# A change to a kernel

A Trainium2 kernel in Tile for eight cores. Each change is traced through the code before it is run; then its result is given, and at the end why.

## The inputs

From the reference program:

~~~python
D_MODEL = 1024
BATCH = 1
SEQ = 256
DEPTH = 2
HEAD_DIM = 64
H_A = 4
H_B = 4
H_C = 8
D_MIX = (H_A + H_B + H_C) * HEAD_DIM
IDX_HEADS = 8
IDX_DIM = 64
TOPK_MAX = 256
DILATIONS = ((128, 1), (512, 4), (2048, 16))
Q_BLOCK = 128
D_FF = 2816
N_MOD = 9
IN_COLS = 3 * D_MIX + IDX_HEADS * IDX_DIM + IDX_DIM + IDX_HEADS
EPS = 1e-6
kernel_name = 'hybrid_dsa_stickbreak_dilated_macaron_adaln'
_drawn_inputs = setup_float32
def setup_float32(seed: int = 0) -> dict:
    key = jax.random.key(0)
    ks = jax.random.split(key, 24)
    f32 = jnp.float32
    L, D = DEPTH, D_MODEL
    def nrm(k, shape, scale):
        return jax.random.normal(k, shape, f32) * scale
    def gain(k, shape):
        return 1.0 + 0.05 * jax.random.normal(k, shape, f32)
    return {
        'x': nrm(ks[0], (BATCH, SEQ, D), 1.0),
        'c': nrm(ks[1], (BATCH, D), 1.0),
        'w_ada': nrm(ks[2], (L, D, N_MOD * D), 0.5 * D ** -0.5),
        'b_ada': nrm(ks[3], (L, N_MOD * D), 0.02),
        'norm_ffn1': gain(ks[4], (L, D)),
        'w_gate1': nrm(ks[5], (L, D, D_FF), D ** -0.5),
        'w_up1': nrm(ks[6], (L, D, D_FF), D ** -0.5),
        'w_down1': nrm(ks[7], (L, D_FF, D), D_FF ** -0.5),
        'norm_mix': gain(ks[8], (L, D)),
        'w_in': nrm(ks[9], (L, D, IN_COLS), D ** -0.5),
        'qn_a': gain(ks[10], (L, HEAD_DIM)),
        'kn_a': gain(ks[11], (L, HEAD_DIM)),
        'qn_c': gain(ks[12], (L, HEAD_DIM)),
        'kn_c': gain(ks[13], (L, HEAD_DIM)),
        'g_out': gain(ks[14], (L, D_MIX)),
        'w_out': nrm(ks[15], (L, D_MIX, D), D_MIX ** -0.5),
        'norm_ffn2': gain(ks[16], (L, D)),
        'w_gate2': nrm(ks[17], (L, D, D_FF), D ** -0.5),
        'w_up2': nrm(ks[18], (L, D, D_FF), D ** -0.5),
        'w_down2': nrm(ks[19], (L, D_FF, D), D_FF ** -0.5),
    }
def setup_float32(seed=0):
    import zlib
    import numpy as np
    out = dict(_drawn_inputs(seed))
    spreads = {}
    factors = {'norm_ffn1': 3.479,
     'qn_a': 6.543,
     'kn_a': 7.548,
     'qn_c': 5.5,
     'kn_c': 6.939,
     'norm_ffn2': 4.286}
    for name, (base, spread) in spreads.items():
        noise = np.random.default_rng([zlib.crc32(name.encode()), seed]).standard_normal(out[name].shape)
        drawn = base * np.exp(spread * noise) if base else spread * noise
        out[name] = jnp.asarray(drawn.astype(out[name].dtype))
    for name, factor in factors.items():
        out[name] = (out[name] * factor).astype(out[name].dtype)
    return out
def setup_inputs():
    return {k: jnp.asarray(v).astype(jnp.bfloat16) for k, v in setup_float32(0).items()}
~~~

## The kernel

This version passes the check below. Parts that the changes do not touch are left out, as marked.

~~~python
import contextlib
import numpy as np
import concourse.bass as bass
from concourse import mybir
BF = mybir.dt.bfloat16
H16 = mybir.dt.float16
F32 = mybir.dt.float32
I32 = mybir.dt.int32
ALU = mybir.AluOpType
ACT = mybir.ActivationFunctionType
AX = mybir.AxisListType
GROUPS = [list(range(8))]
# ... lines 13 to 15 left out
EPS = 1e-6
# ... lines 17 to 33 left out
def _consts():
    slopes = np.exp2(-8.0 * np.arange(1, 13, dtype=np.float32) / 12).astype(np.float32)
    i = np.arange(12)
    sa, sc = slopes[i % 3 == 2], slopes[i % 3 != 2]
    T = np.arange(256)
    dist = (T[:, None] - T[None, :])
    causal = dist >= 0
# ... lines 41 to 49 stand in the diff
    def split(b):
        b = np.maximum(b, -60000.0)
        hi = b.astype(np.float16)
        return np.stack([hi, (b - hi.astype(np.float32)).astype(np.float16)], axis=-2)
    ba = np.zeros((8, 128, 256), np.float32)
    bc = np.zeros((8, 128, 384), np.float32)
    cnt = (dist <= 128) * 1 + (dist % 4 == 0) * 1 + (dist % 16 == 0) * 1
    cnt = np.where(causal, cnt, 0)
    lc = np.where(cnt > 0, np.log(np.maximum(cnt, 1)), NEG).astype(np.float32)
    for r in range(8):
        h = r % 2
        full = np.where(causal, -sa[r // 2] * dist, NEG).astype(np.float32)
        ba[r] = full[h * 128:(h + 1) * 128]
        full = np.where(cnt > 0, -sc[r] * dist, 0).astype(np.float32) + lc
        bc[r, :, 0:128] = full[0:128, 0:128]
        bc[r, :, 128:384] = full[128:256]
# ... lines 66 to 78 left out
def _body(tc, ins, out):
    nc = tc.nc
    cn = {k: nc.inline_tensor(v, name="c_" + k) for k, v in _consts().items()}
    with contextlib.ExitStack() as es:
        pool = es.enter_context(tc.sbuf_pool(name="sb", bufs=1))
        rot = es.enter_context(tc.sbuf_pool(name="rot", bufs=1))
        ps = es.enter_context(tc.psum_pool(name="ps", bufs=1))
        def mm_tile(shape, dt=F32, name="mm"):
            return ps.tile(shape, dt, name=name, tag="mm", bufs=6)
        def sm_tile(shape, dt=F32, name="sm"):
            return ps.tile(shape, dt, name=name, tag="sm", bufs=2)
        def tmp(shape, dt, name, bufs=1):
            return rot.tile(shape, dt, name=name, tag=name, bufs=bufs)
        def mm(*a, **k):
            return nc.tensor.matmul(*a, **k)
# ... lines 94 to 96 left out
        def start(dst, src, after=None):
# ... lines 98 to 115 left out
        def load_const(name, shape, src, dt):
            t = pool.tile(shape, dt, name=name)
            dma(t[:], src)
            return t
# ... lines 120 to 126 left out
        def table(fn):
            nc.scalar.activation(scr2[:], scr[:], fn)
# ... lines 129 to 134 left out
        ident16 = pool.tile([128, 128], H16, name="ident16")
        identb = pool.tile([128, 128], BF, name="identb")
        identf = pool.tile([128, 128], F32, name="identf")
# ... lines 138 to 165 left out
        def load_in(l, part):
            w = ins["w_in"][l]
            ti, th = win[l]
# ... lines 169 to 172 left out
            else:
                dma(ti[:, :, 576:648], w[:, 1280:1352].rearrange("(j p) f -> p j f", p=128))
                dma(ti[:, :, 512:576], w[:, bass.ds(hd * 64 + 1608, 64)].rearrange("(j p) f -> p j f", p=128))
                for dst, off, idx in ((0, 0, hd), (64, 2120, pid), (128, 256, hd), (192, 2632, pid),
                                      (256, 512, hd), (320, 1864, hd), (384, 3144, pid), (448, 1352, hd)):
                    dma(th[:, :, dst:dst + 64], w[:, bass.ds(idx * 64 + off, 64)].rearrange("(j p) f -> p j f", p=128))
        def load_out(l):
            t = pool.tile([128, 12, 128], BF, name=f"wo{l}")
# ... lines 181 to 184 left out
        gu, wd, win, wo = {}, {}, {}, {}
        gu[0, 1] = load_gu(0, 1)
        issue(3)
        pid = nc.partition_id()
        hf = pid % 2
        hd = pid // 2
        wd[0, 1] = load_down(0, 1)
        load_ada(0, 2, 5)
# ... lines 193 to 199 stand in the diff
        nc.vector.memset(phalf[:], -0.5)
# ... lines 201 to 206 stand in the diff
            t = mm_tile([128, 512], name="warm")
            for i in range(n):
                mm(t[:], lhsT=ident16[:], rhs=wz[:], start=True, stop=True)
        def exchange(dst, src, stream, **kw):
            with tc.collective(replica_groups=GROUPS, shared_outs=[dst], sems=1, stream=stream) as cc:
                (recv,) = cc.sems
                inc = cc.remote_dma_broadcast_einops(dst, src, remote_sem=recv, **kw)
                cc.wait_inc(recv, inc, acquire=[dst])
        def gather(dst, src, stream):
            exchange(dst, src, stream, repeat="R p f -> S p R f")
        def a2a(dst, src, stream):
            exchange(dst, src, stream, rearrange="R p S f -> S p R f")
        md = {l: pool.tile([128, 9], F32, name=f"md{l}") for l in range(2)}
        gain = {l: pool.tile([128, 3], F32, name=f"gain{l}") for l in range(2)}
        gates = {l: pool.tile([128, 3], F32, name=f"gate{l}") for l in range(2)}
        mods_mm = []
        def mods_send(l, ms, name):
            nm = len(ms)
            p = sm_tile([128, nm, 8], name="pm" + name)
            for i, m in enumerate(ms):
                for b in range(8):
                    x = mm(p[:, i, b:b + 1], lhsT=ada[l][:, m * 1024 + b * 128:m * 1024 + b * 128 + 128], rhs=cond[:], start=True, stop=True)
            mods_mm.append(x)
            ms_ = pool.tile([128, 8, nm], F32, name="ms" + name)
            nc.scalar.copy(ms_[:], p[:].rearrange("p m b -> p b m"))
            mr = pool.tile([128, 8, nm], F32, name="mr" + name)
            a2a(mr[:], ms_[:], "M")
            return mr
        def mods_recv(l, mr, nm, name, spans):
            red = pool.tile([128, nm], F32, name="red" + name)
            first = nc.vector.tensor_reduce(out=red[:], in_=mr[:].rearrange("p r m -> p m r"), axis=AX.X, op=ALU.add)
# ... lines 238 to 242 left out
        def gain_cols(l, s0, s1):
            nc.vector.scalar_tensor_tensor(out=gain[l][:, s0:s1], in0=md[l][:, 3 * s0 + 1:3 * s1 - 1:3], scalar=1.0,
                                           in1=colt[:, 18 + 2 * s0 + l:17 + 2 * s1 + l:2], op0=ALU.add, op1=ALU.mult)
# ... lines 246 to 267 left out
        def x_first(l, s, h):
            pay = col_pay()
            sq = tmp([128, 128], BF, "sq", 2)
            nc.scalar.activation(sq[:], xT[h][:], ACT.Square)
            nc.vector.tensor_scalar(out=pay[:, 0:128], in0=xT[h][:], scalar1=gain[l][:, s:s + 1], scalar2=None, op0=ALU.mult)
            nc.vector.tensor_copy(pay[:, 128:130], md[l][:, 3 * s:3 * s + 1].to_broadcast([128, 2]))
            return pay, sq
        def x_send(ctx, h, rcv):
            pay, sq = ctx
            st = sm_tile([128, 1], name="st")
            mm(st[:], lhsT=sq[:], rhs=cst[:], start=True, stop=True)
            x = nc.vector.tensor_scalar(out=pay[:, 130:132].bitcast(F32), in0=st[:], scalar1=EPS / 8, scalar2=None, op0=ALU.add)
            gather(rcv[:, h].bitcast(I32), pay[:].bitcast(I32), "AB"[h])
            return x
        sh = {}
        def shift_cols(l):
            p = pool.tile([128, 2], H16, name=f"shp{l}")
            nc.vector.tensor_copy(p[:], md[l][:, 3:4].to_broadcast([128, 2]))
            sh[l] = pool.tile([128, 8, 2], H16, name=f"sh{l}")
            gather(sh[l][:].bitcast(I32), p[:].bitcast(I32), "M")
        def new_rcv(l, s):
# ... lines 289 to 295 stand in the diff
            rb = [None, None]
            def r_first(h):
                ms = tmp([128, 1], F32, "msf", 2)
                nc.vector.tensor_reduce(out=ms[:], in_=rcv[:, h, :, 130:132].bitcast(F32).rearrange("p k c -> p c k"), axis=AX.X, op=ALU.add)
                rc = tmp([128, 1], F32, "rcf", 2)
                nc.gpsimd.tensor_tensor(out=rc[:], in0=ms[:], in1=phalf[:, 0:1], op=ALU.pow)
                return rc
            pend = []
            def block(h, b, rc=None, mid=None):
                o, n = MB[b]
                p = mm_tile([128, 2, 129], name="pgu")
                first = None
                for q, w in enumerate((wg, wu)):
# ... lines 309 to 313 left out
                if rc is not None:
                    rp = sm_tile([128, 128], name="rp")
# ... lines 316 to 318 left out
                bc = tmp([128, 2], F32, "bcol", 3)
# ... lines 320 to 331 left out
            def flush():
                if pend:
                    pend.pop()()
# ... lines 335 to 348 left out
            def finish(h, rs):
# ... lines 350 to 360 left out
                nl, ns, nr = nxt
                box = []
                def a():
                    acc = mm_tile([128, 128], name="acc")
                    for k in range(8):
                        mm(acc[:], lhsT=ident16[:], rhs=rs[:, k, :], start=(k == 0), stop=(k == 7))
                    residual(acc[:], l, s, h)
                    box.append(x_first(nl, ns, h))
                def b():
                    return x_send(box[0], h, nr)
                return a, b
            rc = r_first(0)
            issue(loads[0], block(0, 0, rc))
            prev[0]()
            block(0, 1, None, lambda: issue(loads[1], prev[1]()))
            block(0, 2)
# ... lines 377 to 384 stand in the diff
            block(1, 0, rc)
            block(1, 1)
            if post:
# ... lines 388 to 473 stand in the diff
            ki2 = tmp([128, 256], H16, "ki2")
# ... lines 475 to 560 stand in the diff
            def wdiag(hh, eng):
# ... lines 562 to 572 stand in the diff
                for g in range(2):
                    for q in range(2):
                        ksrc = (ki2 if q == 0 else KK)[64 * q:64 * q + 64, :]
# ... lines 576 to 597 stand in the diff
                    m8 = tmp([128, 8], F32, "m8", 2)
                    nc.vector.max(out=m8[:], in_=wk[:])
                    yield m8
                    if it < 7:
                        nwk = tmp([128, 256], F32, "wk", 2)
                        nc.vector.match_replace(out=nwk[:], in_to_replace=m8[:], in_values=wk[:], imm_value=-3.0e38)
                        wk = nwk
                        yield None
            tk = topk()
            def step(n):
                r = None
# ... lines 609 to 650 stand in the diff
            sto = tmp([128, 4], F32, "sto")
            pbt = mm_tile([128, 2, 128], H16, name="pbt")
            for b in range(2):
                nc.tensor.transpose(pbt[:, b, :], ab[:, b * 128:(b + 1) * 128], ident16[:])
            ptb = tmp([128, 2, 128], H16, "ptb")
            nc.scalar.copy(ptb[:], pbt[:])
            pob = mm_tile([128, 192], name="pob")
            for b in range(2):
                mm(pob[64:128, 0:128], lhsT=V[:, b, 64:128], rhs=ptb[:, b, :], start=(b == 0), stop=(b == 1))
            pobq = sm_tile([128, 64], name="pobq")
            for b in range(2):
# ... lines 662 to 692 stand in the diff
            mm(poc[:, 0:128], lhsT=V[:, 0, 128:192], rhs=ptc[:, 0, :], start=True, stop=True)
            for b in range(2):
                mm(poc[:, 128:256], lhsT=V[:, b, 128:192], rhs=ptc[:, 1 + b, :], start=(b == 0), stop=(b == 1))
            pocq = sm_tile([128, 2, 64], name="pocq")
# ... lines 697 to 712 stand in the diff
            rlb = sm_tile([128, 64], name="rlb")
            for t in range(2):
# ... lines 715 to 727 stand in the diff
            for b in range(2):
                mm(poaq[:], lhsT=pta[b][:], rhs=V[:, b, 0:64], start=(b == 0), stop=(b == 1))
            poa = mm_tile([128, 64], name="poa")
            for t in range(2):
                for b in range(2):
                    mm(poa[64 * t:64 * t + 64, :], lhsT=V[:, b, 0:64], rhs=pta[b][:, 64 * t:64 * t + 64], start=(b == 0), stop=(b == 1))
            pay2 = tmp([128, 68], H16, "pay2")
            nc.scalar.activation(sqo[:], poaq[:], ACT.Square, scale=rls[:, 3:4], accum_out=sto[:, 3:4])
            nc.vector.scalar_tensor_tensor(out=pay2[:, 0:64], in0=poa[:], scalar=gcol[:, 2 + l:3 + l], in1=rlbs[:], op0=ALU.mult, op1=ALU.mult)
            nc.vector.scalar_tensor_tensor(out=pay2[:, 64:68].bitcast(F32), in0=sto[:, 3:4].to_broadcast([128, 2]), scalar=EPS / 4,
                                           in1=hmask[:], op0=ALU.add, op1=ALU.mult)
            od = pool.tile([128, 8, 68], H16, name=f"od{l}", tag="od")
# ... lines 740 to 749 stand in the diff
            pyc = [mm_tile([128, 128], name="pyc") for _ in range(2)]
            pyb = [mm_tile([128, 128], name="pyb") for _ in range(2)]
            pya = [mm_tile([128, 128], name="pya") for _ in range(2)]
            nc.vector.tensor_reduce(out=so[:, 0:4], in_=oc[:, :, 256:264].bitcast(F32).rearrange("p k c -> p c k"), axis=AX.X, op=ALU.add)
            rsqrt(ro[:, 0:4], so[:, 0:4], 4)
            def heads_cb(h):
                for k in range(8):
                    mm(pyc[h][:], lhsT=oc[0:64, k, hs[h]], rhs=wo[l][0:64, k, :], start=(k == 0), stop=(k == 7))
                    if k % 2 == 0:
                        mm(pyb[h][:], lhsT=oc[64:128, k + h, 0:128], rhs=wo[l][64:128, 4 + k // 2, :], start=(k == 0), stop=(k == 6))
            def heads_a(h):
                for kk in range(4):
                    for t in range(2):
                        w = wo[l][0:64, 8 + kk, :] if t == 0 else wo[l][64:128, kk, :]
                        x = mm(pya[h][64 * t:64 * t + 64, :], lhsT=od[64 * t:64 * t + 64, 2 * kk + h, 0:64], rhs=w, start=(kk == 0), stop=(kk == 3))
                return x
            def scale_cb(h):
                nc.scalar.mul(y3[h][:, 0, :], pyc[h][:], ro[:, h:h + 1])
                nc.vector.tensor_scalar(out=y3[h][:, 1, :], in0=pyb[h][:], scalar1=ro[:, 2 + h:3 + h], scalar2=None, op0=ALU.mult)
            pyt = [None, None]
            def join(h, gs):
                for g in gs:
# ... lines 772 to 786 stand in the diff
            join(1, (2,))
            residual(pyt[0][:], l, 1, 0)
            c0 = x_first(nxt[0], nxt[1], 0)
            residual(pyt[1][:], l, 1, 1)
            x_send(c0, 0, nxt[2])
            c1 = x_first(nxt[0], nxt[1], 1)
            table(ACT.Silu)
            issue(loads2, x_send(c1, 1, nxt[2]))
            warm(2)
        mods_recv(0, mra, 2, "a", ((0, 2),))
        gain_cols(0, 0, 1)
        rcv = new_rcv(0, 0)
        for h in range(2):
            nc.vector.tensor_scalar(out=pay0[h][:, 0:128], in0=xT[h][:], scalar1=gain[0][:, 0:1], scalar2=None, op0=ALU.mult)
            x = nc.vector.tensor_copy(pay0[h][:, 128:130], md[0][:, 0:1].to_broadcast([128, 2]))
            x = x_send((pay0[h], sq0[h]), h, rcv)
# ... lines 803 to 806 left out
        gcol = pool.tile([128, 4], F32, name="gcol")
        gam = pool.tile([128, 2], F32, name="gam")
        for dst, off, idx in ((0, 512, pid), (64, 256, hd)):
            nc.scalar.dma_start(out=rows[32:34, dst:dst + 64], in_=ins["g_out"][:, bass.ds(idx * 64 + off, 64)])
        for dst in (0, 64):
# ... lines 812 to 815 left out
        def hook0():
# ... lines 817 to 819 left out
            def post():
# ... lines 821 to 828 left out
            return post
        def hook0b():
            mrd = mods_send(0, [5, 6, 7, 8], "d")
            def post():
# ... lines 833 to 835 left out
            return post
        mrc = []
        def hook1a():
            mrc.append(mods_send(1, list(range(9)), "c"))
        def hook1():
            mods_recv(1, mrc[0], 9, "c", ((0, 9),))
            shift_cols(1)
            gain_cols(1, 0, 3)
            gate_cols(1, 0, 3)
# ... lines 845 to 853 stand in the diff
                maskb = load_const("maskb", [128, 256], cn["maskb"][bass.ds(hf, 1)].rearrange("o p f -> (o p) f"), H16)
                biasc = load_const("biasc", [128, 2, 384], cn["biasc"][bass.ds(pid, 1)].rearrange("o p s f -> (o p) s f"), H16)
                biasa = load_const("biasa", [128, 2, 256], cn["biasa"][bass.ds(pid, 1)].rearrange("o p s f -> (o p) s f"), H16)
                load_ada(0, 5, 7)
                load_ada(0, 7, 9)
                ada[1] = pool.tile([128, 9216], BF, name="ada1")
# ... lines 860 to 864 left out
                n1 = len(todo)
                gu[1, 1] = load_gu(1, 1)
                wd[1, 1] = load_down(1, 1)
                win[1] = alloc_in(1)
                load_in(1, 1)
                load_in(1, 0)
                wo[1] = load_out(1)
            else:
                gu[1, 2] = load_gu(1, 2)
# ... lines 874 to 880 stand in the diff
            else:
                end = ffn(1, 2, 2, rcv2, None, nop)
                end[0]()
~~~

## The check

Each version is built for the chip and then run in the instruction-level simulator with its race detector on. The run must end, and the outputs must be finite and agree with the reference within bounds. A version can fail by a data race, a semaphore race, a deadlock, NaN or inf, wrong values, a read of memory that it has not written, or a refusal by the build. The simulator fills memory that was never written with NaN and refuses most reads of bytes that still belong to an earlier tile. Tile gives a tile its slot at its first write; tiles of one tag take their slots in the order in which the code first writes them, while other ready work may be reordered; a deadlock over slots is found when the kernel is built.

## Change 1, to the kernel above

~~~diff
--- before.py
+++ after.py
@@ -41,9 +41,9 @@
     c = {}
     c["identf"] = np.eye(128, dtype=np.float32)
     c["ident16"] = np.eye(128, dtype=np.float16)
-    blk = np.zeros((128, 2), np.float32)
-    blk[:64, 0] = 1
-    blk[64:, 1] = 1
+    blk = np.zeros((128, 128), np.float16)
+    blk[:64, :64] = 1 / 64
+    blk[64:, 64:] = 1 / 64
     c["blk"] = blk
     im = np.where(causal, -T[None, :] * 1e-25, NEG).astype(np.float32)
     c["idxmask"] = im.reshape(2, 128, 256)
@@ -193,7 +193,7 @@
         win[0] = alloc_in(0)
         load_in(0, 1)
         load_in(0, 0)
-        blk = load_const("blk", [128, 2], cn["blk"][:, :], F32)
+        blk = load_const("blk", [128, 128], cn["blk"][:, :], H16)
         cst = pool.tile([128, 1], BF, name="cst")
         nc.vector.memset(cst[:], 1.0 / 1024)
         phalf = pool.tile([128, 8], F32, name="phalf")
@@ -201,6 +201,8 @@
         gsc = pool.tile([128, 3], F32, name="gsc")
         nc.vector.memset(gsc[:], 0.5)
         nc.vector.memset(gsc[:, 1:2], 1.0)
+        cmean = pool.tile([128, 128], BF, name="cmean")
+        nc.vector.memset(cmean[:], 1.0 / 128)
         wz = pool.tile([128, 512], H16, name="wz")
         nc.vector.memset(wz[:], 0.0)
         def warm(n):
@@ -289,7 +291,7 @@
             return pool.tile([128, 2, 8, PW], H16, name=f"rcv{l}{s}", tag=f"rcv{s}")
         def residual(p, l, s, h):
             nc.vector.scalar_tensor_tensor(out=xT[h][:], in0=p, scalar=gates[l][:, s:s + 1], in1=xT[h][:], op0=ALU.mult, op1=ALU.add)
-        def ffn(l, i, s, rcv, nxt, prev, loads=(0, 0, 0, 0), hook=None, pre=None):
+        def ffn(l, i, s, rcv, nxt, prev, loads=(0, 0, 0, 0), hook=None):
             wg, wu = gu[l, i]
             d = wd[l, i]
             hid = [tmp([128, 3, 128], H16, "hid", 2) for _ in range(2)]
@@ -377,8 +379,6 @@
             if nxt is None:
                 dgate = tmp([128, 128], H16, "dgate")
                 nc.vector.tensor_scalar(out=dgate[:], in0=ident16[:], scalar1=gates[l][:, s:s + 1], scalar2=None, op0=ALU.mult)
-            if pre:
-                pre[0]()
             fA = finish(0, down(0))
             rc = r_first(1)
             post = hook() if hook else None
@@ -388,86 +388,59 @@
                 post()
             fA[0]()
             block(1, 2, None, fA[1])
-            if pre:
-                pre[1]()
+            flush()
+            if i == 1:
+                nc.scalar.preload_act_table_set("natural_log_exp_and_others")
             return finish(1, down(1))
-        def bias_cols(l, blocks, name):
-            nb = len(blocks)
-            pb = mm_tile([128, nb], name="pb")
-            for i, (w, o, n) in enumerate(blocks):
-                for j in range(8):
-                    mm(pb[0:n, i:i + 1], lhsT=w[:, j, o:o + n], rhs=sh[l][:, j, 0:1],
-                       start=(j == 0 and i == 0), stop=(j == 7), skip_group_check=True)
-            bc = tmp([128, nb], F32, "bc" + name)
-            for i, (w, o, n) in enumerate(blocks):
-                if i == 0 or n < 128:
-                    k = sum(x[2] == n for x in blocks)
-                    nc.scalar.copy(bc[0:n, i:i + k], pb[0:n, i:i + k])
-            bd = tmp([128, nb, 128], H16, "bd" + name)
-            for i, (w, o, n) in enumerate(blocks):
-                nc.vector.tensor_scalar(out=bd[0:n, i, :], in0=ident16[0:n, :], scalar1=bc[0:n, i:i + 1], scalar2=None, op0=ALU.mult)
-            return bd
-        def bias_row(l, parts):
-            br = tmp([1, 200], H16, "brow")
-            p = mm_tile([1, 200], name="pbr")
-            d0 = 0
-            for i, (w, o, n) in enumerate(parts):
-                for j in range(8):
-                    mm(p[:, d0:d0 + n], lhsT=sh[l][:, j, 0:1], rhs=w[:, j, o:o + n],
-                       start=(j == 0 and i == 0), stop=(j == 7), skip_group_check=True)
-                d0 += n
-            nc.scalar.copy(br[:, 0:d0], p[:, 0:d0])
-            return br
-        def bias_kq(l, box):
-            ti, th = win[l]
-            box.append(bias_cols(l, ((th, 0, 128), (th, 128, 128), (ti, 512, 128), (th, 448, 64)), "k"))
-        def bias_v(l, box):
-            ti, th = win[l]
-            box.append(bias_row(l, ((th, 256, 192), (ti, 640, 8))))
-        def bias_i(l, box):
-            ti, th = win[l]
-            box.append(bias_cols(l, [(ti, b * 128, 128) for b in range(4)], "i"))
+        def diag(dst, n, col):
+            nc.vector.tensor_scalar(out=dst, in0=ident16[0:n, 0:n], scalar1=col, scalar2=None, op0=ALU.mult)
         def rsqrt(dst, src, n):
             t = tmp([128, n], F32, "ln", 2)
             nc.scalar.activation(t[:], src, ACT.Ln)
             nc.scalar.activation(dst, t[:], ACT.Exp, scale=-0.5)
-        def mix(l, rm, nxt, prev, bias, loads, loads2, hook, hook2):
+        def mix(l, rm, nxt, prev, loads, loads2, hook, hook2):
             ti, th = win[l]
-            ms, rc, rinv, e2, pkk = ([None, None] for _ in range(5))
+            rm_st = rm[:, :, :, 130:132].bitcast(F32)
+            ms, rc = [None, None], [None, None]
             rib = tmp([128, 256], H16, "rib")
             rbq = tmp([128, 256], F32, "rbq")
-            rib_q = rib[:, bass.ds(hf * 128, 128)]
+            msr = tmp([128, 256], BF, "msr")
+            qsl = bass.ds(hf * 128, 128)
             hs = (slice(0, 128), slice(128, 256))
             def own(j):
                 return rm[:, bass.ds(hf, 1), j, 0:128].rearrange("p o t -> p (o t)")
             def stats(h):
                 ms[h] = tmp([128, 1], F32, "ms", 2)
-                nc.vector.tensor_reduce(out=ms[h][:], in_=rm[:, h, :, 130:132].bitcast(F32).rearrange("p k c -> p c k"), axis=AX.X, op=ALU.add)
+                nc.vector.tensor_reduce(out=ms[h][:], in_=rm_st[:, h].rearrange("p k c -> p c k"), axis=AX.X, op=ALU.add)
+            def spread(h):
+                rp = sm_tile([128, 128], name="rp2")
+                mm(rp[:], lhsT=ms[h][:].to_broadcast([128, 128]), rhs=identf[:], start=True, stop=True)
+                ln = tmp([128, 128], F32, "lnm", 2)
+                nc.scalar.activation(ln[:], rp[:], ACT.Ln)
+                nc.scalar.activation(rib[:, hs[h]], ln[:], ACT.Exp, scale=0.5)
+                nc.scalar.activation(rbq[:, hs[h]], ln[:], ACT.Exp, scale=-0.5)
+                nc.scalar.mul(msr[:, hs[h]], rp[:], EPS)
+            def col_rc(h):
                 rc[h] = tmp([128, 1], F32, "rc", 2)
                 rsqrt(rc[h][:], ms[h][:], 1)
-                e2[h] = tmp([128, 1], F32, "e2", 2)
-                nc.vector.tensor_scalar(out=e2[h][:], in0=ms[h][:], scalar1=EPS, scalar2=None, op0=ALU.mult)
-                rinv[h] = tmp([128, 1], F32, "rinv", 2)
-                nc.vector.tensor_mul(rinv[h][:], ms[h][:], rc[h][:])
-            def spread(h):
-                rp = sm_tile([128, 256], name="rp2")
-                mm(rp[:, 128:256], lhsT=rinv[h][:].to_broadcast([128, 128]), rhs=identf[:], start=True, stop=False, skip_group_check=True)
-                mm(rp[:, 0:128], lhsT=rc[h][:].to_broadcast([128, 128]), rhs=identf[:], start=False, stop=True, skip_group_check=True)
-                nc.scalar.copy(rib[:, hs[h]], rp[:, 128:256])
-                nc.scalar.copy(rbq[:, hs[h]], rp[:, 0:128])
-            def proj_kk(h):
+            def proj_kk(h, n):
+                p = mm_tile([128, n], name="pkk")
                 for j in range(8):
-                    x = mm(pkk[h][:], lhsT=ti[:, j, 512:640], rhs=rm[:, h, j, 0:128], start=(j == 0), stop=False, skip_group_check=True)
+                    x = mm(p[:], lhsT=ti[:, j, 512:640], rhs=rm[:, h, j, 0:n], start=(j == 0), stop=False, skip_group_check=True)
                     if h == 1 and j == 0:
                         issue(loads, x)
-            def proj_qk(h, qs=(0, 1)):
-                for q in qs:
+                return p
+            def proj_qk(h, n):
+                p = mm_tile([128, 2, n], name="pqk")
+                for q in range(2):
                     for j in range(8):
-                        mm(pqk[:, q, hs[h]], lhsT=th[:, j, q * 128:q * 128 + 128], rhs=rm[:, h, j, 0:128],
-                           start=(h == 0 and q == 0 and j == 0), stop=False, skip_group_check=True)
+                        mm(p[:, q, :], lhsT=th[:, j, q * 128:q * 128 + 128], rhs=rm[:, h, j, 0:n],
+                           start=(q == 0 and j == 0), stop=False, skip_group_check=True)
+                return p
             def proj_v(h):
                 for j in range(8):
                     mm(pv[:, h, :], lhsT=rm[:, h, j, 0:128], rhs=th[:, j, 256:448], start=(h == 0 and j == 0), stop=False, skip_group_check=True)
+                rank1(pv[:, h, :], rib[0:1, hs[h]], br[:, 0:192])
             def rank1(dst, lhsT, rhs):
                 mm(dst, lhsT=lhsT, rhs=rhs, start=False, stop=True, skip_group_check=True)
             KK = tmp([128, 256], H16, "KK")
@@ -475,86 +448,85 @@
             QK = tmp([128, 2, 256], H16, "QK")
             Q1, K1 = QK[:, 0, :], QK[:, 1, :]
             V = tmp([128, 2, 192], H16, "V")
-            def evac_kk(h):
-                nc.vector.tensor_mul(KK[:, hs[h]], pkk[h][:], rbq[:, hs[h]])
-                nc.vector.tensor_mul(ki2[0:64, hs[h]], pkk[h][64:128, :], rbq[64:128, hs[h]])
+            def evac_kk(h, p):
+                nc.vector.tensor_mul(KK[:, hs[h]], p[:, 0:128], rbq[:, hs[h]])
+                nc.vector.tensor_mul(ki2[0:64, hs[h]], p[64:128, 0:128], rbq[64:128, hs[h]])
             def evac_v(h):
                 nc.scalar.mul(V[:, h, :], pv[:, h, :], rc[h][:])
-            def norm0(h):
-                sqk = tmp([128, 2, 128], F32, "sqk", 2)
-                nc.scalar.activation(sqk[:], pqk[:, :, hs[h]], ACT.Square)
+            def norm_sq(p):
+                sqk = tmp([128, 2, 128], BF, "sqk", 2)
+                nc.scalar.activation(sqk[:], p[:, :, 0:128], ACT.Square)
                 return sqk
-            def norm1(h, sqk):
-                pn = sm_tile([128, 4], name="pn")
+            def norm_rs(h, sqk):
+                pn = sm_tile([128, 2, 128], name="pn")
+                mm(pn[:], lhsT=blk[:], rhs=sqk[:], start=True, stop=False, skip_group_check=True)
                 for q in range(2):
-                    mm(pn[:, 2 * q:2 * q + 2], lhsT=sqk[:, q, :], rhs=blk[:], start=True, stop=True)
-                nv = tmp([128, 4], F32, "nv", 2)
-                nc.vector.tensor_scalar(out=nv[:], in0=pn[:], scalar1=1.0 / 64, scalar2=e2[h][:], op0=ALU.mult, op1=ALU.add)
-                nr = tmp([128, 4], F32, "nr", 2)
-                rsqrt(nr[:], nv[:], 4)
-                return nr
-            def norm2(h, nr):
-                nk2 = tmp([128, 4, 64], F32, "nk2", 2)
-                nc.scalar.copy(nk2[:], nr[:].unsqueeze(2).to_broadcast([128, 4, 64]))
-                pnb = sm_tile([128, 2, 128], name="pnb")
-                for q in range(2):
-                    mm(pnb[:, q, :], lhsT=nk2[:, 2 * q:2 * q + 2, :].rearrange("p a b -> p (a b)"), rhs=identf[:], start=True, stop=True)
+                    mm(pn[:, q, :], lhsT=cmean[:], rhs=msr[:, hs[h]], start=False, stop=True, skip_group_check=True)
                 nb = tmp([128, 2, 128], F32, "nb", 2)
-                nc.scalar.mul(nb[:, 0, :], pnb[:, 0, :], gam[:, l:l + 1])
-                nc.scalar.copy(nb[:, 1, :], pnb[:, 1, :])
+                nc.scalar.activation(nb[:], pn[:], ACT.Ln)
+                nc.scalar.activation(nb[:], nb[:], ACT.Exp, scale=-0.5)
                 return nb
-            table(ACT.Ln)
-            pkk[0] = mm_tile([128, 128], name="pkk")
-            proj_kk(0)
+            def norm_mul(h, p, nb):
+                nc.vector.scalar_tensor_tensor(out=QK[:, 0, hs[h]], in0=p[:, 0, 0:128], scalar=gam[:, l:l + 1], in1=nb[:, 0, :], op0=ALU.mult, op1=ALU.mult)
+                nc.vector.tensor_mul(QK[:, 1, hs[h]], p[:, 1, 0:128], nb[:, 1, :])
+            kA = proj_kk(0, 129)
             stats(0)
-            pqk = mm_tile([128, 2, 256], name="pqk")
-            proj_qk(0)
-            fresh = not bias
+            qA = proj_qk(0, 129)
+            bc = tmp([128, 3], F32, "bck")
+            nc.scalar.copy(bc[:, 0:1], kA[:, 128:129])
+            nc.scalar.copy(bc[:, 1:3], qA[:, :, 128])
+            bd = tmp([128, 3, 128], H16, "bdk")
+            for i in range(3):
+                diag(bd[:, i, :], 128, bc[:, i:i + 1])
+            prev[0]()
+            pbr = mm_tile([1, 200], name="pbr")
+            for w, o, n, d in ((th, 256, 192, 0), (ti, 640, 8, 192)):
+                for j in range(8):
+                    mm(pbr[:, d:d + n], lhsT=sh[l][:, j, 0:1], rhs=w[:, j, o:o + n], start=(d == 0 and j == 0), stop=(j == 7), skip_group_check=True)
+            br = tmp([1, 200], H16, "brow")
             spread(0)
-            if fresh:
-                bias_kq(l, bias)
-            prev[0]()
             prev[1]()
-            if fresh:
-                bias_v(l, bias)
-            bd, br = bias[:2]
-            rank1(pkk[0][:], bd[:, 2, :], rib[:, hs[0]])
-            evac_kk(0)
+            nc.scalar.copy(br[:], pbr[:])
+            rank1(kA[:, 0:128], bd[:, 0, :], rib[:, hs[0]])
+            evac_kk(0, kA)
             for q in range(2):
-                rank1(pqk[:, q, hs[0]], bd[:, q, :], rib[:, hs[0]])
-            sqA = norm0(0)
+                rank1(qA[:, q, 0:128], bd[:, 1 + q, :], rib[:, hs[0]])
+            sqA = norm_sq(qA)
+            col_rc(0)
             pv = mm_tile([128, 2, 192], name="pv")
             proj_v(0)
-            rank1(pv[:, 0, :], rib[0:1, hs[0]], br[:, 0:192])
+            nbA = norm_rs(0, sqA)
+            norm_mul(0, qA, nbA)
             evac_v(0)
-            if fresh:
-                bias_i(l, bias)
-            else:
-                warm(2)
-            bi = bias[2]
-            pkk[1] = mm_tile([128, 128], name="pkk")
-            proj_kk(1)
+            QI = [(ti, b * 128, 128) for b in range(4)] + [(th, 448, 64)]
+            pb = mm_tile([128, 5], name="pb")
+            for i, (w, o, n) in enumerate(QI):
+                for j in range(8):
+                    mm(pb[0:n, i:i + 1], lhsT=w[:, j, o:o + n], rhs=sh[l][:, j, 0:1], start=(i == 0 and j == 0), stop=(j == 7), skip_group_check=True)
+            bci = tmp([128, 5], F32, "bci")
+            nc.scalar.copy(bci[:, 0:4], pb[:, 0:4])
+            nc.scalar.copy(bci[0:64, 4:5], pb[0:64, 4:5])
             stats(1)
+            kB = proj_kk(1, 128)
+            bi = tmp([128, 5, 128], H16, "bdi")
+            for i, (w, o, n) in enumerate(QI):
+                diag(bi[0:n, i, 0:n], n, bci[0:n, i:i + 1])
             pqi = [mm_tile([128, 2, 128], name="pqi") for _ in range(2)]
             def proj_qi(b):
                 for j in range(8):
                     mm(pqi[b // 2][:, b % 2, :], lhsT=ti[:, j, b * 128:b * 128 + 128], rhs=own(j), start=(b % 2 == 0 and j == 0), stop=False, skip_group_check=True)
             def bias_qi(b):
-                rank1(pqi[b // 2][:, b % 2, :], bi[:, b, :], rib_q)
+                rank1(pqi[b // 2][:, b % 2, :], bi[:, b, :], rib[:, qsl])
+            spread(1)
             proj_qi(0)
-            proj_qi(1)
             pwi = sm_tile([128, 8], name="pwi")
             for j in range(8):
                 mm(pwi[:], lhsT=own(j), rhs=ti[:, j, 640:648], start=(j == 0), stop=False)
-            spread(1)
-            proj_qi(2)
-            rank1(pkk[1][:], bd[:, 2, :], rib[:, hs[1]])
-            mm(pwi[:], lhsT=rib[0:1, bass.ds(hf * 128, 128)], rhs=br[:, 192:200], start=False, stop=True)
-            evac_kk(1)
+            mm(pwi[:], lhsT=rib[0:1, qsl], rhs=br[:, 192:200], start=False, stop=True)
+            proj_qi(1)
+            rank1(kB[:], bd[:, 0, :], rib[:, hs[1]])
             bias_qi(0)
             bias_qi(1)
-            qi = tmp([128, 4, 128], H16, "qi")
-            nc.scalar.copy(qi[:, 0:2], pqi[0][:])
             wsel = tmp([128, 8], F32, "wsel")
             nc.vector.tensor_copy(wsel[:], pwi[:])
             wdg = tmp([128, 8, 128], H16, "wdg")
@@ -562,11 +534,16 @@
                 for h in hh:
                     eng.tensor_scalar(out=wdg[:, h, :], in0=ident16[:], scalar1=wsel[:, h:h + 1], scalar2=None, op0=ALU.mult)
             wdiag((5, 7), nc.gpsimd)
+            wdiag((0, 2), nc.vector)
+            evac_kk(1, kB)
+            qi = tmp([128, 4, 128], H16, "qi")
+            nc.scalar.copy(qi[:, 0:2], pqi[0][:])
+            proj_qi(2)
             proj_qi(3)
             bias_qi(2)
             bias_qi(3)
             nc.scalar.copy(qi[:, 2:4], pqi[1][:])
-            wdiag((0, 2, 1, 3), nc.vector)
+            wdiag((1, 3, 4, 6), nc.vector)
             rl = tmp([128, 8, 256], H16, "rl")
             for gp in range(2):
                 pr = [mm_tile([128, 2, 256], name="pr") for _ in range(2)]
@@ -576,22 +553,23 @@
                         mm(pr[q][:, g, :], lhsT=qi[64 * q:64 * q + 64, 2 * gp + g, :], rhs=ksrc, start=True, stop=True)
                 nc.vector.tensor_scalar(out=rl[:, 4 * gp:4 * gp + 3:2, :], in0=pr[0][:], scalar1=0.0, scalar2=None, op0=ALU.max)
                 nc.scalar.activation(rl[:, 4 * gp + 1:4 * gp + 4:2, :], pr[1][:], ACT.Relu)
-                if gp == 0:
-                    wdiag((4, 6), nc.vector)
             pqb = sm_tile([128, 128], name="pqb")
             for j in range(8):
                 mm(pqb[0:64, :], lhsT=th[:, j, 448:512], rhs=own(j), start=(j == 0), stop=False)
-            mm(pqb[0:64, :], lhsT=bd[0:64, 3, 0:64], rhs=rib[0:64, bass.ds(hf * 128, 128)], start=False, stop=True)
+            mm(pqb[0:64, :], lhsT=bi[0:64, 4, 0:64], rhs=rib[0:64, qsl], start=False, stop=True)
+            qbr = tmp([128, 128], F32, "qbr")
+            nc.scalar.copy(qbr[0:64, :], pqb[0:64, :])
+            qb = tmp([128, 128], H16, "qb")
+            nc.gpsimd.tensor_tensor(out=qb[0:64, :], in0=qbr[0:64, :], in1=rbq[0:64, qsl], op=ALU.mult)
+            qB = proj_qk(1, 128)
+            for q in range(2):
+                rank1(qB[:, q, :], bd[:, 1 + q, :], rib[:, hs[1]])
+            sqB = norm_sq(qB)
             psc = sm_tile([128, 256], name="psc")
-            for i, h in enumerate((0, 2, 1, 3, 4, 6, 5, 7)):
+            for i, h in enumerate((0, 2, 1, 3, 5, 7, 4, 6)):
                 mm(psc[:], lhsT=wdg[:, h, :], rhs=rl[:, h, :], start=(i == 0), stop=(i == 7))
             S = tmp([128, 256], F32, "S")
             nc.vector.tensor_add(S[:], psc[:], idxmask[:])
-            qbr = tmp([128, 128], F32, "qbr")
-            nc.scalar.copy(qbr[0:64, :], pqb[0:64, :])
-            nrA = norm1(0, sqA)
-            qb = tmp([128, 128], H16, "qb")
-            nc.gpsimd.tensor_tensor(out=qb[0:64, :], in0=qbr[0:64, :], in1=rbq[0:64, bass.ds(hf * 128, 128)], op=ALU.mult)
             def topk():
                 wk = S
                 for it in range(8):
@@ -609,42 +587,52 @@
                 for _ in range(n):
                     r = next(tk)
                 return r
-            proj_qk(1)
-            for q in range(2):
-                rank1(pqk[:, q, hs[1]], bd[:, q, :], rib[:, hs[1]])
-            sqB = norm0(1)
-            nbA = norm2(0, nrA)
-            step(2)
-            nc.vector.tensor_mul(QK[:, :, hs[0]], pqk[:, :, hs[0]], nbA[:])
+            nbB = norm_rs(1, sqB)
             pz = mm_tile([128, 256], name="pz")
             mm(pz[:], lhsT=ident16[:], rhs=maskb[:], start=True, stop=False)
             mm(pz[:], lhsT=qb[0:64, :], rhs=KK[0:64, ::-1], start=False, stop=True)
+            step(2)
             zc = tmp([128, 256], F32, "tz")
             nc.vector.tensor_scalar(out=zc[:], in0=pz[:], scalar1=640.0, scalar2=None, op0=ALU.min)
-            uu = tmp([128, 256], F32, "uu")
+            norm_mul(1, qB, nbB)
             nc.scalar.activation(zc[:], zc[:], ACT.Exp, scale=0.125)
             nc.scalar.activation(zc[:], zc[:], ACT.Ln, bias=1.0)
+            uu = tmp([128, 256], F32, "uu")
             nc.scalar.activation(uu[:], zc[:], ACT.Exp, scale=-1.0)
-            step(2)
-            nrB = norm1(1, sqB)
-            proj_v(1)
-            rank1(pv[:, 1, :], rib[0:1, hs[1]], br[:, 0:192])
-            step(2)
-            pp = tmp([128, 257], F32, "pp")
-            nc.gpsimd.memset(pp[:, 0:1], 1.0)
-            nc.vector.tensor_tensor_scan(out=pp[:, 1:257], data0=uu[:], data1=uu[:], initial=1.0, op0=ALU.mult, op1=ALU.bypass)
-            ab = tmp([128, 256], H16, "ab")
-            nc.gpsimd.tensor_tensor(out=ab[:, ::-1], in0=pp[:, 0:256], in1=pp[:, 1:257], op=ALU.subtract)
-            post = hook() if hook else None
             pl = mm_tile([128, 384], name="pl")
             for i in range(2):
                 mm(pl[:], lhsT=ident16[:], rhs=biasc[:, i, :], start=(i == 0), stop=False, skip_group_check=True)
             pa = mm_tile([128, 256], name="pa")
             for i in range(2):
                 mm(pa[:], lhsT=ident16[:], rhs=biasa[:, i, :], start=(i == 0), stop=False, skip_group_check=True)
-            nbB = norm2(1, nrB)
+            mm(pl[:, 0:128], lhsT=Q1[64:128, 0:128], rhs=K1[64:128, 0:128], start=False, stop=True, skip_group_check=True)
+            mm(pl[:, 128:384], lhsT=Q1[64:128, 128:256], rhs=K1[64:128, :], start=False, stop=True, skip_group_check=True)
+            mm(pa[:], lhsT=Q1[0:64, qsl], rhs=K1[0:64, :], start=False, stop=True, skip_group_check=True)
+            proj_v(1)
+            col_rc(1)
+            step(2)
+            mx = tmp([128, 3], F32, "mx")
+            lsum = tmp([128, 3], F32, "lsum")
+            rls = tmp([128, 4], F32, "rls")
+            pc = tmp([128, 384], H16, "pc")
+            dg = tmp([128, 2, 128], H16, "dg")
+            QB = ((0, 128), (128, 256))
+            for q, (o, n) in enumerate(QB):
+                nc.vector.tensor_reduce(out=mx[:, q:q + 1], in_=pl[:, o:o + n], axis=AX.X, op=ALU.max, negate=True)
             evac_v(1)
-            nc.vector.tensor_mul(QK[:, :, hs[1]], pqk[:, :, hs[1]], nbB[:])
+            for q, (o, n) in enumerate(QB):
+                nc.scalar.activation(pc[:, o:o + n], pl[:, o:o + n], ACT.Exp, bias=mx[:, q:q + 1], accum_out=lsum[:, q:q + 1])
+            step(1)
+            pp = tmp([128, 257], F32, "pp")
+            nc.gpsimd.memset(pp[:, 0:1], 1.0)
+            nc.vector.tensor_tensor_scan(out=pp[:, 1:257], data0=uu[:], data1=uu[:], initial=1.0, op0=ALU.mult, op1=ALU.bypass)
+            ab = tmp([128, 256], H16, "ab")
+            nc.gpsimd.tensor_tensor(out=ab[:, ::-1], in0=pp[:, 0:256], in1=pp[:, 1:257], op=ALU.subtract)
+            step(2)
+            nc.vector.reciprocal(rls[:, 0:2], lsum[:, 0:2])
+            for q in range(2):
+                nc.scalar.mul(dg[:, q, :], ident16[:], rls[:, q:q + 1])
+            post = hook() if hook else None
             pay = tmp([128, 264], H16, "payo")
             nc.gpsimd.memset(pay[64:128, 128:256], 0.0)
             sqo = tmp([128, 64], F32, "sqo", 2)
@@ -662,31 +650,10 @@
                 mm(pobq[:], lhsT=ptb[:, b, :], rhs=V[:, b, 64:128], start=(b == 0), stop=(b == 1))
             nc.scalar.mul(pay[64:128, 0:128], pob[64:128, 0:128], gcol[64:128, l:l + 1])
             nc.scalar.activation(sqo[:], pobq[:], ACT.Square, scale=1.0 / 16, accum_out=sto[:, 2:3])
-            mm(pl[:, 0:128], lhsT=Q1[64:128, 0:128], rhs=K1[64:128, 0:128], start=False, stop=True, skip_group_check=True)
-            mm(pl[:, 128:384], lhsT=Q1[64:128, 128:256], rhs=K1[64:128, :], start=False, stop=True, skip_group_check=True)
-            mm(pa[:], lhsT=Q1[0:64, bass.ds(hf * 128, 128)], rhs=K1[0:64, :], start=False, stop=True, skip_group_check=True)
-            warm(5)
-            step(3)
-            mx = tmp([128, 3], F32, "mx")
-            lsum = tmp([128, 3], F32, "lsum")
-            rls = tmp([128, 4], F32, "rls")
-            pc = tmp([128, 384], H16, "pc")
-            dg = tmp([128, 2, 128], H16, "dg")
-            QB = ((0, 128), (128, 256))
-            for q, (o, n) in enumerate(QB):
-                nc.vector.tensor_reduce(out=mx[:, q:q + 1], in_=pl[:, o:o + n], axis=AX.X, op=ALU.max, negate=True)
-            for q, (o, n) in enumerate(QB):
-                nc.scalar.activation(pc[:, o:o + n], pl[:, o:o + n], ACT.Exp, bias=mx[:, q:q + 1], accum_out=lsum[:, q:q + 1])
-            step(4)
-            nc.vector.reciprocal(rls[:, 0:2], lsum[:, 0:2])
-            for q in range(2):
-                nc.scalar.mul(dg[:, q, :], ident16[:], rls[:, q:q + 1])
-            m8 = step(2)
             pct = mm_tile([128, 3, 128], name="pct")
             mm(pct[:, 0, :], lhsT=pc[:, 0:128], rhs=dg[:, 0, :], start=True, stop=True)
             for b in range(2):
                 mm(pct[:, 1 + b, :], lhsT=pc[:, 128 + b * 128:256 + b * 128], rhs=dg[:, 1, :], start=True, stop=True)
-            warm(1)
             ptc = tmp([128, 3, 128], H16, "ptc")
             nc.scalar.copy(ptc[:], pct[:])
             poc = mm_tile([64, 256], name="poc")
@@ -697,16 +664,24 @@
             mm(pocq[:, 0, :], lhsT=ptc[:, 0, :], rhs=V[:, 0, 128:192], start=True, stop=True)
             for b in range(2):
                 mm(pocq[:, 1, :], lhsT=ptc[:, 1 + b, :], rhs=V[:, b, 128:192], start=(b == 0), stop=(b == 1))
+            step(5)
+            nc.vector.scalar_tensor_tensor(out=pay[:, 260:264].bitcast(F32), in0=sto[:, 2:3].to_broadcast([128, 2]), scalar=EPS / 4,
+                                           in1=hmask[:], op0=ALU.add, op1=ALU.mult)
+            nc.scalar.mul(pay[0:64, 0:256], poc[:], gcol[0:64, l:l + 1])
+            for h in range(2):
+                nc.scalar.activation(sqo[:], pocq[:, h, :], ACT.Square, scale=512.0 ** -0.5, accum_out=sto[:, h:h + 1])
+            step(2)
+            nc.vector.tensor_scalar(out=pay[:, 256:260].bitcast(F32), in0=sto[:, 0:2], scalar1=EPS / 8, scalar2=None, op0=ALU.add)
+            oc = pool.tile([128, 8, 264], H16, name=f"oc{l}", tag="oc")
+            gather(oc[:].bitcast(I32), pay[:].bitcast(I32), "A")
+            m8 = step(1)
             mb = tmp([128, 256], F32, "mb")
             nc.vector.tensor_scalar(out=mb[:], in0=S[:], scalar1=m8[:, 7:8], scalar2=NEG, op0=ALU.is_lt, op1=ALU.mult)
             la2 = tmp([128, 256], F32, "la2")
             nc.vector.tensor_tensor_reduce(out=la2[:], in0=pa[:], in1=mb[:], scale=-1.0, scalar=3.0e38, op0=ALU.add, op1=ALU.min, accum_out=mx[:, 2:3])
             pac = tmp([128, 256], H16, "pac")
             nc.scalar.activation(pac[:], la2[:], ACT.Exp, bias=mx[:, 2:3], scale=-1.0, accum_out=lsum[:, 2:3])
-            nc.vector.tensor_scalar(out=pay[0:64, 0:256], in0=poc[:], scalar1=gcol[0:64, l:l + 1], scalar2=None, op0=ALU.mult)
             nc.vector.reciprocal(rls[:, 2:3], lsum[:, 2:3])
-            for h in range(2):
-                nc.scalar.activation(sqo[:], pocq[:, h, :], ACT.Square, scale=512.0 ** -0.5, accum_out=sto[:, h:h + 1])
             pat = [mm_tile([128, 128], H16, name="pat") for _ in range(2)]
             for b in range(2):
                 nc.tensor.transpose(pat[b][:], pac[:, b * 128:(b + 1) * 128], ident16[:])
@@ -715,13 +690,8 @@
                 mm(rlb[64 * t:64 * t + 64, :], lhsT=rls[:, 2:3].to_broadcast([128, 64]), rhs=identf[:, 64 * t:64 * t + 64], start=True, stop=True)
             pta = [tmp([128, 128], H16, "pta", 2) for _ in range(2)]
             nc.vector.tensor_copy(pta[0][:], pat[0][:])
-            nc.vector.tensor_copy(pta[1][:], pat[1][:])
+            nc.scalar.copy(pta[1][:], pat[1][:])
             nc.vector.tensor_scalar(out=rls[:, 3:4], in0=rls[:, 2:3], scalar1=1.0 / 16, scalar2=None, op0=ALU.mult)
-            nc.vector.tensor_scalar(out=pay[:, 256:260].bitcast(F32), in0=sto[:, 0:2], scalar1=EPS / 8, scalar2=None, op0=ALU.add)
-            nc.vector.scalar_tensor_tensor(out=pay[:, 260:264].bitcast(F32), in0=sto[:, 2:3].to_broadcast([128, 2]), scalar=EPS / 4,
-                                           in1=hmask[:], op0=ALU.add, op1=ALU.mult)
-            oc = pool.tile([128, 8, 264], H16, name=f"oc{l}", tag="oc")
-            gather(oc[:].bitcast(I32), pay[:].bitcast(I32), "A")
             rlbs = tmp([128, 64], F32, "rlbs")
             nc.scalar.copy(rlbs[:], rlb[:])
             poaq = sm_tile([128, 64], name="poaq")
@@ -740,10 +710,6 @@
             gather(od[:].bitcast(I32), pay2[:].bitcast(I32), "B")
             if post:
                 post()
-            if hook2:
-                hook2()
-            else:
-                warm(4)
             so = tmp([128, 6], F32, "so")
             ro = tmp([128, 6], F32, "ro")
             y3 = [tmp([128, 3, 128], H16, "y3", 2) for _ in range(2)]
@@ -772,15 +738,17 @@
                     mm(pyt[h][:], lhsT=y3[h][:, g, :], rhs=ident16[:], start=(g == 0), stop=(g == 2))
             heads_cb(0)
             heads_cb(1)
-            nc.vector.tensor_reduce(out=so[:, 4:6], in_=od[:, :, 64:68].bitcast(F32).rearrange("p k c -> p c k"), axis=AX.X, op=ALU.add)
-            rsqrt(ro[:, 4:6], so[:, 4:6], 2)
             for h in range(2):
                 scale_cb(h)
-            heads_a(0)
-            heads_a(1)
             for h in range(2):
                 pyt[h] = sm_tile([128, 128], name="pyt")
                 join(h, (0, 1))
+            if hook2:
+                hook2()
+            nc.vector.tensor_reduce(out=so[:, 4:6], in_=od[:, :, 64:68].bitcast(F32).rearrange("p k c -> p c k"), axis=AX.X, op=ALU.add)
+            rsqrt(ro[:, 4:6], so[:, 4:6], 2)
+            heads_a(0)
+            heads_a(1)
             nc.vector.tensor_scalar(out=y3[0][:, 2, :], in0=pya[0][:], scalar1=ro[:, 4:5], scalar2=None, op0=ALU.mult)
             nc.scalar.mul(y3[1][:, 2, :], pya[1][:], ro[:, 5:6])
             join(0, (2,))
@@ -845,9 +813,7 @@
         end = nop
         for l in range(2):
             rm = new_rcv(l, 1)
-            bias = []
-            end = ffn(l, 1, 0, rcv, (l, 1, rm), end, (0, 0, 10, 3) if l == 0 else (2, 3, 5, 0), hook0 if l == 0 else None,
-                      None if l == 0 else (lambda: bias_kq(1, bias), lambda: (bias_v(1, bias), bias_i(1, bias))))
+            end = ffn(l, 1, 0, rcv, (l, 1, rm), end, (0, 0, 10, 3) if l == 0 else (2, 3, 5, 0), hook0 if l == 0 else None)
             if l == 0:
                 hmask = load_const("hmask", [128, 2], cn["hmask"][bass.ds(pid, 1)].rearrange("o p f -> (o p) f"), F32)
                 idxmask = load_const("idxmask", [128, 256], cn["idxmask"][bass.ds(hf, 1)].rearrange("o p f -> (o p) f"), F32)
@@ -874,7 +840,7 @@
                 wd[1, 2] = load_down(1, 2)
                 n1 = None
             rcv2 = new_rcv(l, 2)
-            mix(l, rm, (l, 2, rcv2), end, bias, n1, 4 if l == 0 else 0, hook0b if l == 0 else None, hook1a if l == 0 else None)
+            mix(l, rm, (l, 2, rcv2), end, n1, 4 if l == 0 else 0, hook0b if l == 0 else None, hook1a if l == 0 else None)
             if l == 0:
                 rcv = new_rcv(1, 0)
                 end = ffn(0, 2, 2, rcv2, (1, 0, rcv), nop, (3, 0, 6, 0), hook1)
~~~

### Trace

1. Hunks in order.
- `_consts`: `blk` becomes [128,128] fp16 with two 64-blocks of 1/64; the loader follows in shape and dtype.
- New `cmean`, bf16 [128,128], 1/128.
- `ffn`: loses `pre`, gains `flush()` and `preload_act_table_set` for `i == 1`.
- `mix`: `bias_cols`/`bias_row` go; biases come from column 128 of 129-wide projections, and from `pbr` and `pb`. `spread` uses Ln/Exp and writes `rib`, `rbq`, `msr`. The q/k norm uses `blk` and `cmean` matmuls into `pn`.
- Split `qA`/`qB` replace `pqk`; `step` calls, `wdiag` calls and the attention order move.
- `oc` gather moves before the head-A softmax; `hook2` moves between the first `join` and `heads_a`.
- Call sites lose `bias` and `pre`.

2. Names and arity. `mix(l, rm, nxt, prev, loads, loads2, hook, hook2)` gets eight arguments: `l, rm, (l, 2, rcv2), end, n1, 4 or 0, hook0b, hook1a`. The `ffn` calls pass at most eight positionals against nine parameters. `pre`, `bias`, `pkk` and `e2` have no printed reader left. Left-out lines could name them; that is not guessed at.

3. Column 128: who writes it? `x_first` does `tensor_copy(pay[:, 128:130], md[l][:, 3 * s:3 * s + 1]...)`; for `rm`, s=1, so column `md[:,3]`, the same column `shift_cols` sends. It travels in `gather(rcv[:, h]...)`. So `kA[:, 128:129]` is W^T·shift, equal to the old `bias_cols` product. `qA[:, :, 128]` is [128,2] into `bc[:, 1:3]`. Then `bd[:,0]` serves kk and `bd[:, 1 + q]` serves q and k, and the rank1 calls use those indices for both halves.

4. Accumulation bits. `proj_qk` starts only at q=0, j=0; that clears the whole bank, so q=1, j=0 overwrites columns 129 to 257, as the Trainium skill's PSUM page states. Size is 2·129·4 = 1032 bytes, one bank. `pb` starts at i=0 on 128 rows; i=4 writes 64 rows of a clear column, and `bci` copies only `[0:64, 4:5]` of it. `pbr` restarts only at d=0, and d=192 overwrites. `pn`: `blk` writes all 256 columns with start, then each `cmean` adds onto set bits.

5. Arithmetic. `rp[m,n] = sum_k ms[k]·I[k,n] = ms[n]`. `rib` = exp(0.5 ln) = sqrt(ms), the old ms·rsqrt(ms); `rbq` = ms^-0.5. `pn` = (1/64)·sum of squares + 128·(1/128)·EPS·ms[n], the old `nv`. Exp at -0.5 gives the old `nr`. `gam` multiplies q only, as before. 1/64 and 1/128 are exact. Does bf16 `sqk` spoil it? Rounding is about 2^-9 per term before averaging 64 positive terms; small. All Ln arguments are positive, so no NaN begins here.

6. Operands. `blk` is fp16 against bf16 `sqk`: mixed 16-bit operands also occur in the printed `heads_cb` (fp16 `oc`, bf16 `wo`), which this builder accepts. `spread` multiplies fp32 by fp32. `norm_mul` reads one PSUM tensor, one SBUF tensor and an SBUF scalar column, within the VectorE limit of one PSUM tensor input. `qb` on GpSimd reads SBUF only, because `qbr` was copied out first. `rm_st` is a [128,2,8,1] fp32 view; indexing h leaves "p k c".

7. Top-k generator. Eight `m8` yields and seven `None` yields make 15. New calls: 2+2+1+2+5+2+1 = 15, and the last `step(1)` returns the eighth `m8`. `S` is written before the first step. No StopIteration occurs.

8. `wdg`: (5,7), (0,2), (1,3,4,6) cover all eight before `psc`, whose order tuple also names all eight.

9. Half-dependent reads. `rib[:, qsl]` may be either half; its first readers, the `pwi` rank matmul and `bias_qi`, come after `spread(1)`. `KK` and `ki2` half 1 are written by `evac_kk(1, kB)` before the `pr` and `pz` matmuls. `norm_mul(0)` and `norm_mul(1)` both precede the `pl` and `pa` products. `V` half 1 is written by `evac_v(1)` after `col_rc(1)`, before `pob`.

10. "mm" slots, six. First-write order: kA, qA, acc, pbr, pv, pb; kB is seventh, and the readers of acc and those of kA, `bc` and `evac_kk(0)`, are earlier. For pqi0 and pqi1, qA is freed by `norm_mul(0)` and pbr by its copy into `br`. The first `pr` pair sees pv live, with kB and the pqi tiles being evacuated by instructions already written. Later pv, qB, pz, pl, pa make five. At the end pyc, pyb, pya are six, with poa, pat and pa read beforehand. No cycle.

11. "sm" slots, two. rp2, st, pn, rp2, pwi, pqb, psc, pn are each read before a later need. Suspicion at the end for l=0: `pyt[0]` and `pyt[1]` are first written by `join(h, (0, 1))` and live until `residual`; then `hook2` → `mods_send(1, list(range(9)), "c")` asks for a third sm tile, `pm`, of 72 columns. `pm` must wait for `residual(pyt[0][:], l, 1, 0)`. Does that residual need `pm`? It needs `join(0, (2,))`, from `y3[0][:, 2, :]`, from `pya` by `heads_a`, which uses "mm" slots, `od` and `wo`. None touches `pm`, `ms_` or `mr`. The tag order is pyt0, pyt1, pm, st, and the first sm tile after `pm` is `st` in `x_send(c0, 0, ...)`, after that residual. The heads_a work is ready without a slot of that tag and may move ahead, so `pm` is delayed, not locked. A scheduler that held TensorE strictly in code order would lock here; the stated rule allows other ready work to move.

12. Does a collective close that loop? `a2a(mr[:], ms_[:], "M")` follows `pm`; the next gather, stream "A", comes after it and nothing before the residual waits on either. The order of exchanges on A, B and M is the same on each core and unchanged from before.

13. `oc` payload. Rows 64–127 columns 0:128 come from pob and 128:256 from memset; rows 0–63 from `nc.scalar.mul(pay[0:64, 0:256], poc[:], ...)`; 256:260 and 260:264 on all rows. `sto[:, 2:3]` is written by pobq's Square before its read, `sto[:, 0:2]` by the two pocq Squares before theirs. All 264 columns are written before the gather.

14. `flush()` before `down(1)`: it pops only `if pend`, so a second call is empty. The preload stands after the pending block. The set holds Ln and Exp per the ScalarE page. Whether the builder has this method is not shown by the page.

15. Space: lnm +1024, msr +512, cmean +256, blk about +248; gone are nk2 2048 and half of sqk 1024, with the bd pair level at 2048. No growth.

16. Forecast: no printed line carries a sure fault. The riskiest new access is `pm` taking an sm slot between the joins; `residual(pyt[0][:], l, 1, 0)`, independent of `pm`, closes it. Should that reasoning fail, the build would report a slot deadlock. A pass is expected.

Verdict before the run: it passes the check (chance of passing: 77 in 100).

### Result

The version deadlocked.

~~~text
concourse.bass_interp.DeadlockException: Deadlock detected!
Tile pmc_1208 (needed by I-1209, InstMatmult from kernel.py::93) is waiting for a slot of tag 'sm' of pool 'ps' (bufs=2); all of that tag's slots are held by pyt_1202, pyt_1205.
If the tiles on a line above must be live at the same time, raise bufs= for their tag or give some of them another tag.
Core 0, ins I-1210, InstMatmult from kernel.py::93 deadlocked waiting for instruction I-1209, InstMatmult from kernel.py::93 to start in instruction I-1210
Core 0, ins I-1211, InstMatmult from kernel.py::93 deadlocked waiting for instruction I-1209, InstMatmult from kernel.py::93 to start in instruction I-1211
Core 0, ins I-1213, InstMatmult from kernel.py::93 deadlocked waiting for instruction I-1210, InstMatmult from concourse/kernels/
~~~

## Trying a fix

The message says that `pmc`, the `sm` tile of `mods_send(1, list(range(9)), "c")`, has no slot: `bufs=2`, and `pyt_1202` and `pyt_1205` hold both. I-1209 is its waiting matmul; I-1210 and I-1211 wait for I-1209. The message is cut after that. The change put `hook2()` after `join(h, (0, 1))` had first written both `pyt` tiles. Each frees its slot only after `join(h, (2,))` and `residual`, which need `heads_a` and stand behind `pmc` in the code. Step 11 saw this hold but relied on `heads_a` moving ahead; the run shows that the hold did not resolve. A repair must give `pmc` its slot before both `pyt` tiles take theirs. Calling `hook2()` just before their loop does so, and leaves it between `scale_cb` and `heads_a` without more PSUM.

~~~diff
--- before.py
+++ after.py
@@ -741,9 +741,9 @@
             for h in range(2):
                 scale_cb(h)
+            if hook2:
+                hook2()
             for h in range(2):
                 pyt[h] = sm_tile([128, 128], name="pyt")
                 join(h, (0, 1))
-            if hook2:
-                hook2()
             nc.vector.tensor_reduce(out=so[:, 4:6], in_=od[:, :, 64:68].bitcast(F32).rearrange("p k c -> p c k"), axis=AX.X, op=ALU.add)
             rsqrt(ro[:, 4:6], so[:, 4:6], 2)
~~~

`pmc` now follows `rlb` and `poaq`, whose readers `rlbs` and the `sqo` Square stand earlier. Its only reader, the copy into `ms_`, needs neither `pyt`, so a slot frees for the second `pyt`. The next `st` still follows `residual` of `pyt[0]`. The tag count stays two and no space is added. The remaining risk is a numeric fault or race elsewhere in the large change that the deadlock hid; the printed lines show none, so a pass is likely. Chance of passing: 86 in 100.

The patched version passed the check.

The run confirms that the order with `hook2()` before the loop over `pyt` builds and passes; it was not run on a chip. The patch cures the fault: `pm` frees its slot through the copy into `ms_`, which needs no `pyt`. It gives up the change's placing of `join(h, (0, 1))` ahead of the 72 `pm` matmuls. The try's sentence that a repair must give `pmc` its slot before both `pyt` tiles take theirs is too strict: a call of `hook2()` after `residual(pyt[0][:], l, 1, 0)` would come when that residual has freed a slot, though no run tried it, and the message itself names a larger `bufs=` or another tag. No run tested the change's other hunks alone.

## Why change 1 failed

The rule that decides the case is in the message: a tile waits until a slot of its tag is free. The readers that free the two `pyt` slots depend on matmuls written after those of `pm`. The closing edge is likely that TensorE work keeps its written order; the message prints no edge back to `pyt`. Before the change, `hook2()` stood ahead of both `pyt` tiles, so `pm` took its slot first.

On a chip. The build stops while the instructions are being ordered, so no program exists and nothing reaches a chip.

The trace in hindsight. Step 11 found the exact place: `pm` as a third "sm" tile between the joins. It then closed it with "The heads_a work is ready without a slot of that tag and may move ahead, so `pm` is delayed, not locked." That took a permission to reorder as a guarantee that TensorE's later matmuls would overtake a blocked one. No printed line grants it, and its own next sentence described the failing case. Counting `bufs=2` against two tiles live across `hook2()`, with their release by `residual` depending on later matmuls, showed the danger before the run. Step 16 repeated the assumption.

Step 2 also miscounted: the new `ffn` has eight parameters, not nine; the calls still fit. Step 10's list of "mm" tiles leaves out some (pbt, pob, pct, poc), and step 11's list of "sm" tiles leaves out pobq, pocq, rlb, poaq and the pm of `hook0b`; neither changes the result.

To carry over. When a call that allocates a PSUM tile is moved between the first write and the last read of tiles of its tag, count the tag's live tiles against `bufs`. If they exceed it, the release depends on matmuls written later and TensorE keeps its written order, expect a deadlock and do not count on those matmuls overtaking the blocked one.
